# A change to a kernel

A Trainium2 kernel in raw Bass. Each change is traced through the code before it is run; then its result is given, and at the end why.

## The inputs

From the reference program:

~~~python
D_MODEL = 2048
BATCH = 1
SEQ = 256
DEPTH = 2
PLE_DIM = 256
POOL_EXPAND = 2
E_POOL = POOL_EXPAND * D_MODEL
POOL_WINDOWS = (2, 4, 8, 16)
N_POOL_GROUPS = len(POOL_WINDOWS)
G_POOL = E_POOL // N_POOL_GROUPS
N_HEADS = D_MODEL // 128
Q_RANK = 512
KV_RANK = 512
NOPE_DIM = 128
ROPE_DIM = 64
V_DIM = 128
QK_DIM = NOPE_DIM + ROPE_DIM
E_MLA = N_HEADS * V_DIM
ROPE_THETA = 10000.0
Q_BLOCK = 128
SM_SCALE = QK_DIM ** -0.5
NEG_INF = -1e30
EPS = 1e-6
N_POOL_LAYERS = (DEPTH + 1) // 2
N_MLA_LAYERS = DEPTH // 2
MLA_IN_DIM = Q_RANK + KV_RANK + ROPE_DIM + E_MLA
DEPTH_2 = 1
MEM_LEN = 256
HEAD_DIM = 64
A_WIDTH = 3 * D_MODEL // 8
A_HEADS = A_WIDTH // HEAD_DIM
A_PATTERNS = ((128, 1), (512, 4), (2048, 16))
B_WIDTH = D_MODEL // 4
B_HEADS = B_WIDTH // HEAD_DIM
BLOCK_Q = 128
C_HEADS = 4
C_VW = 3 * D_MODEL // 8
C_DV = C_VW // C_HEADS
C_DK = C_DV // 2
C_KW = C_HEADS * C_DK
C_GATE_RANK = 16
C_GATE_TAU = 16.0
C_CHUNK = 64
MIX_WIDTH = A_WIDTH + B_WIDTH + C_VW
def setup_inputs(seed=0):
    out = dict(first_inputs(seed))
    for name, value in second_inputs(seed + 1).items():
        if name != "x":
            out[name + "_2"] = value
    return out
def setup_inputs(seed=0):
    import zlib
    import numpy as np
    out = dict(_drawn_inputs(seed))
    spreads = {}
    factors = {'pool_scale': 2.949,
     'mla_q_norm': 4.87,
     'mla_kv_norm': 3.716,
     'ple_norm': 8.0,
     'mem_norm_2': 8.0,
     'f_bias_2': 64.0,
     'c_gate_b_2': 7.554,
     'c_norm_2': 5.779,
     'norm_cross_2': 8.0,
     'conv_b_2': 38.233,
     'norm_ffn_2': 8.0}
    for name, (base, spread) in spreads.items():
        noise = np.random.default_rng([zlib.crc32(name.encode()), seed]).standard_normal(out[name].shape)
        drawn = base * np.exp(spread * noise) if base else spread * noise
        out[name] = __import__('jax').numpy.asarray(drawn.astype(out[name].dtype))
    for name, factor in factors.items():
        out[name] = (out[name] * factor).astype(out[name].dtype)
    return out
~~~

## The kernel

This version passes the check below. Parts that the changes do not touch are left out, as marked.

~~~python
import math
from collections import defaultdict
from contextlib import ExitStack, contextmanager
import numpy as np
import concourse.bass as bass
from concourse import mybir
F32, F32R, I32 = mybir.dt.float32, mybir.dt.float32r, mybir.dt.int32
ACT = mybir.ActivationFunctionType
ALU = mybir.AluOpType
AXX = mybir.AxisListType.X
D = 2048
T = 256
KT = D // 128
NCH = D // 512
EPS = 1e-6
E_POOL = 4096
WINDOWS = (2, 4, 8, 16)
HEADS = 16
Q_RANK = KV_RANK = 512
NOPE, ROPE, VD = 128, 64, 128
A_W, B_W, C_KW, C_VW = 768, 512, 384, 768
A_H, B_H, C_H, C_DK, C_DV = 12, 8, 4, 96, 192
Z_W = 3 * A_W + 3 * B_W + B_H + 2 * C_KW + 2 * C_VW + 16
Z_QA, Z_KA, Z_VA = 0, A_W, 2 * A_W
Z_QB, Z_KB, Z_VB = 3 * A_W, 3 * A_W + B_W, 3 * A_W + 2 * B_W
Z_FL = 3 * A_W + 3 * B_W
Z_QC = Z_FL + B_H
Z_KC = Z_QC + C_KW
Z_VC = Z_KC + C_KW
Z_RC = Z_VC + C_VW
Z_GL = Z_RC + C_VW
D_FF = 5504
FKT = D_FF // 128
BUCKETS, MAX_DIST = 32, 2048
MASKED = -1e30
MIN_W = (Q_RANK + KV_RANK + ROPE + D) // 7
ZW = 480
Z_COLS = [(c * ZW, min(ZW, Z_W - c * ZW)) for c in range(13)]
Z_ORDER = [12, 8, 9, 10, 11, 0, 1, 2, 3, 4, 5, 6, 7]
HYB_HEADS = A_H + B_H
HYB_UNITS = [3, 3] + [2] * 13 + [0] * (HYB_HEADS + 3 - 15)
OUT_ORDER = [0, 1, 2, 5, 6, 7, 3, 4]
OUT_UNITS = [(0, g) for g in OUT_ORDER[:7]] + [(1, g) for g in OUT_ORDER[:3]] + [(0, OUT_ORDER[7])] + [(1, g) for g in OUT_ORDER[3:]]
assert Z_FL == 8 * ZW and 12 * ZW <= Z_W - 16
RAW, RING, LEAD = 8, 4, 3
LINEARS = [("pool", 160, 24), ("pool_out", 64, 4), ("proj0", 4, 4), ("gate0", 32, 4), ("mla_in", 24, 3), ("uq", 12, 6),
           ("heads", 48, 12), ("mla_out", 32, 4), ("proj1", 4, 4), ("gate1", 32, 4), ("ckv", 8, 1), ("z", 104, 13),
           ("out2", 32, 4), ("cq", 8, 1), ("cv", 8, 1), ("co", 8, 4), ("up", 176, 22), ("down", 90, 4)]
UNITS_END = {n: sum(u for _, u, _ in LINEARS[:k + 1]) for k, (n, _, _) in enumerate(LINEARS)}
CHUNKS_END = {n: sum(c for _, _, c in LINEARS[:k + 1]) for k, (n, _, _) in enumerate(LINEARS)}
TOTAL_UNITS = UNITS_END["down"]
POOL_QUADS = [20, 24, 28]
P0, P1, P2, P3 = ([("plain", c, (k, k + 1)) for k in range(0, 20, 2)] for c in range(NCH))
PQ = [[("quad", n, k)] for n, k in enumerate(POOL_QUADS)]
# ... lines 55 to 69 stand in the diff
    for p, steps in enumerate(pairs):
        for kind, c, kts in steps:
            if kind == "plain":
                loads.append((kts, c))
                released.append(products)
                products += 1
                plain_end[c] = products
            else:
                j1, j2 = (kts, kts + 1), (kts + 2, kts + 3)
                loads += [(j1, 2 * p), (j1, 2 * p + 1), (j2, 2 * p + 1), (j2, 2 * p)]
                released += [products + 3, products + 3, products + 5, products + 6]
                products += 7
                last_quad = products
        quads_end.append(last_quad)
    return loads, released, quads_end, plain_end
SINCE_POOL_OUT = 3 * 2 * len(POOL_QUADS)
POOL_LOADS, POOL_RELEASED, POOL_QUADS_END, POOL_PLAIN_END = quad_tables(UNITS_END["pool"], POOL_OUT, 0)
DOWN_LOADS, DOWN_RELEASED, DOWN_QUADS_END, DOWN_PLAIN_END = quad_tables(UNITS_END["up"], DOWN, SINCE_POOL_OUT)
RELEASED = list(range(UNITS_END["pool"])) + POOL_RELEASED
RELEASED += range(UNITS_END["pool_out"] + SINCE_POOL_OUT, UNITS_END["up"] + SINCE_POOL_OUT)
RELEASED += DOWN_RELEASED
ALL_PRODUCTS = TOTAL_UNITS + SINCE_POOL_OUT + 3 * 2 * len(DOWN_QUADS)
assert len(RELEASED) == TOTAL_UNITS and len(POOL_LOADS) == 64 and len(DOWN_LOADS) == 90
assert POOL_RELEASED[-RAW:] == [UNITS_END["pool_out"] + SINCE_POOL_OUT - RAW + n for n in range(RAW)]
HEAD_CHUNKS = [("gate", 3), ("k", 0), ("v", 0), ("k", 1), ("gate", 4), ("v", 1), ("k", 2), ("gate", 5), ("v", 2),
               ("k", 3), ("v", 3), ("gate", 6)]
BEFORE_HEADS = 3
HEAD_UNITS = {c: UNITS_END["uq"] + sum(8 if kind == "gate" else 2 for kind, _ in HEAD_CHUNKS[:n + 1]) for n, c in enumerate(HEAD_CHUNKS)}
STEP_UNITS = [3, 3] + [2, 3] * 6 + [0] * 4
OUT_STEPS = [0] * 14 + [2, 1, 1, 1]
FIRST_TURN = 11
AFTER_GATES = 14
assert sum(STEP_UNITS) == 36 and len(STEP_UNITS) == len(OUT_STEPS) == HEADS + 2
GATE_FIRST = MIN_W - (Q_RANK + KV_RANK - 2 * MIN_W) - ROPE
GAINS = [("pre0", "pre_norm", 0), ("pre1", "pre_norm", 1), ("ple0", "ple_norm", 0), ("ple1", "ple_norm", 1),
         ("pool_scale", "pool_scale", 0), ("q_norm", "mla_q_norm", 0), ("kv_norm", "mla_kv_norm", 0),
         ("mix", "norm_mix_2", 0), ("cross", "norm_cross_2", 0), ("ffn", "norm_ffn_2", 0), ("mem", "mem_norm_2", None),
         ("conv_b", "conv_b_2", 0), ("conv_w0", "conv_w_2", (0, 0)), ("conv_w1", "conv_w_2", (0, 1)), ("conv_w2", "conv_w_2", (0, 2))]
GAIN_TILES = {"pre0": 16, "pre1": 16, "ple0": 16, "ple1": 16, "pool_scale": 32, "q_norm": 4, "kv_norm": 4, "mix": 16,
              "cross": 16, "ffn": 16, "mem": 16, "conv_b": 43, "conv_w0": 43, "conv_w1": 43, "conv_w2": 43}
GAIN = {name: sum(list(GAIN_TILES.values())[:k]) for k, name in enumerate(GAIN_TILES)}
GAIN_COLS = sum(GAIN_TILES.values())
def laid_out(inputs):
    def features(a):
        return np.ascontiguousarray(a.T.reshape(-1, 128, a.shape[0]).transpose(1, 0, 2))
    columns = []
    for _, name, row in GAINS:
        v = inputs[name] if row is None else inputs[name][row]
        columns.append(np.asarray(v).reshape(-1, 128).T)
    uq = np.asarray(inputs["mla_w_uq"])[0].reshape(Q_RANK, HEADS, NOPE + ROPE)
    ukv = np.asarray(inputs["mla_w_ukv"])[0].reshape(KV_RANK, HEADS, NOPE + VD)
    def parted(w, *parts):
        return np.ascontiguousarray(np.concatenate([w[:, :, p].reshape(w.shape[0], -1) for p in parts], 1)[None])
    x_columns = [columns[0], features(np.asarray(inputs["x"])[0]).reshape(128, KT * T)]
    return {"x_features": np.ascontiguousarray(np.concatenate(x_columns, 1)), "mem_features": features(np.asarray(inputs["mem_2"])[0]),
            "mla_w_uq": parted(uq, slice(NOPE, None), slice(0, NOPE)), "mla_w_ukv": parted(ukv, slice(0, NOPE), slice(NOPE, None)),
            "p_features": np.stack([features(np.asarray(inputs["p"])[n, 0]) for n in range(2)]),
            "gain_columns": np.ascontiguousarray(np.concatenate(columns, 1))}
def shape_constants():
    s, t = np.arange(128)[:, None], np.arange(256)[None, :]
    ident = np.eye(128, dtype=np.float32)
    edge = np.ones((1, 4, 16), np.float32)
    for j, w in enumerate(WINDOWS):
        edge[0, j, :w - 1] = np.float32(w) / np.arange(1, w, dtype=np.float32)
    causal = np.where(s + 128 - t >= 0, 0.0, MASKED).astype(np.float32)
    m = np.arange(384)
    dist = 255 - m
    d = np.maximum(dist, 1).astype(np.float32)
    half = BUCKETS // 2
    large = half + (np.log(d / half) / math.log(MAX_DIST / half) * (BUCKETS - half)).astype(np.int32)
    bucket = np.where(dist < half, dist, np.minimum(large, BUCKETS - 1))
    rel = np.zeros((33, 384), np.float32)
    for c in range(384):
        if dist[c] >= 0:
            rel[bucket[c], c] = 1.0
            kept = int(dist[c] <= 128) + int(dist[c] % 4 == 0) + int(dist[c] % 16 == 0)
            rel[32, c] = np.log(np.float32(kept)) if kept else MASKED
        else:
            rel[32, c] = MASKED
    a, b = np.arange(128)[:, None], np.arange(128)[None, :]
# ... lines 150 to 160 left out
class Tally:
# ... lines 162 to 170 left out
    def slot(self, k=0):
        return (self.n.get("unit", 0) + self.n.get("more", 0) + k) % RING
# ... lines 173 to 182 left out
def units_of(nkt, width=512):
    per = 1024 // width if width < 256 else 2
    return [tuple(range(k, min(k + per, nkt))) for k in range(0, nkt, per)]
def build(nc, a, out):
# ... lines 187 to 189 left out
    def S(name):
        if name not in sems:
            sems[name] = ctx.enter_context(nc.semaphore(name))
        return sems[name]
    base = (nc.sbuf_base + 63) // 64 * 64
    limit = nc.sbuf_usable_end
    def at(name, off, shape, dt=F32):
        size = int(np.prod(shape[1:])) * 4
        assert base + off + size <= limit, (name, base + off + size - limit)
        return nc.alloc_sbuf_tensor_at(name, shape, dt, offset=base + off)[:]
    pos = [0]
    def fixed(name, shape, dt=F32):
        off = pos[0]
        pos[0] += (int(np.prod(shape[1:])) * 4 + 31) // 32 * 32
        return at(name, off, shape, dt)
    raw = fixed("raw", [128, RAW, 1024])
    w_hi = fixed("w_hi", [128, RING, 1024], F32R)
    w_lo = fixed("w_lo", [128, RING, 1024], F32R)
# ... lines 208 to 212 left out
    sums = fixed("square_sums", [128, 16, 2, 4])
# ... lines 214 to 219 left out
    def arena(name, off, shape, dt=F32):
        return at(name, A0 + off, shape, dt)
# ... lines 222 to 277 left out
    relb = arena("rel_bias", 32768, [128, A_H, T])
    Z0 = 32768 + A_H * T * 4
    z = arena("z", Z0, [128, 2, Z_W])
    MIX0 = Z0 + 2 * Z_W * 4
    HQH = [arena(f"hybrid_q_k_split{m}", MIX0 + 12416 + 3072 * m, [128, 2 * T], F32R) for m in range(2)]
    HQL = [arena(f"hybrid_q_lo{m}", MIX0 + 14464 + 3072 * m, [128, T], F32R) for m in range(2)]
    HQK = [arena(f"hybrid_qk_T{n}", MIX0 + 2048 * n, [128, 2, T]) for n in range(2)]
    HLG = [arena(f"hybrid_logits{n}", MIX0 + 4096 + 1536 * n, [128, 384]) for n in range(3)]
    HPT = [arena(f"hybrid_p_T{n}", MIX0 + 8704 + 1536 * n, [128, 3, 128]) for n in range(2)]
    hnmx, hpsm, hprc = (arena(f"hybrid_{n}", MIX0 + 11776 + 32 * k, [128, 4, 2]) for k, n in enumerate(("neg_max", "prob_sum", "prob_scale")))
    lgd = arena("log_decay", 110784, [128, 2, 392])
    la = arena("gate_abs", MIX0, [128, 2, 392])
    lm = arena("gate_min", MIX0 + 3136, [128, 2, 392])
    glt = arena("gl_T", MIX0 + 6272, [17, T])
    w2a = arena("gate_w2", MIX0 + 7296, [17, C_KW])
    trio = arena("running_sum", MIX0 + 8832, [128, 256])
    relone = arena("rel_onehot", MIX0 + 9856, [33, 384])
    relrow = arena("rel_rows", MIX0 + 11392, [A_H, 384])
    reltab = arena("rel_table", MIX0 + 13440, [33, A_H])
    fbias = arena("f_bias", MIX0 + 13504, [128, B_H])
    lf8 = arena("log_forget", MIX0 + 13536, [128, 2, B_H])
    crow, ncrow = junk[0:B_H, 0:256], junk[0:B_H, 256:512]
    Z_LATE = Z0 + 4 * 2 * ZW
    gcum = arena("gla_sums", Z_LATE, [96, C_H * T])
    gdiag = arena("gla_diagonal", Z_LATE + 4096, [128, 128])
    gmask = arena("gla_masks", Z_LATE + 4608, [128, 2, 7, 64])
    cnb = arena("c_norm", Z_LATE + 8192, [128, C_DV])
    gq = arena("gla_q_T", Z_LATE + 4 * Z_W, [96, C_H, T])
    gat = arena("gla_attn", Z_LATE + 4 * Z_W + 4096, [128, 3, C_H, 128])
    assert 8192 + 4 * C_DV <= 6 * ZW * 4 and 4096 + 6144 <= 6 * ZW * 4
    gk, gks = (arena(f"gla_{name}", MIX0 + o, [96, C_H, T]) for o, name in ((0, "k_T"), (12288, "k_decayed")))
    ge = arena("gla_decay", MIX0 + 4096, [96, C_H * T])
    gqs = arena("gla_q_decayed", MIX0 + 8192, [96, C_H, 128])
    gst = arena("gla_two_heads", MIX0 + 12288, [96, 2, T])
    gmv = arena("gla_two_heads_compact", MIX0 + 8192, [96, 2, 2, 128])
    def head_halves(x, lv, second, odd):
        size = T >> lv
        return x.rearrange("p (a b j s) -> p a b j s", b=2, a=2, s=size)[:, :, odd, :, second * (size // 2):(second + 1) * (size // 2)]
    def attn_of(odd):
        return gat[:, 0:2].rearrange("p t (a b) n -> p (t a) b n", b=2)[:, :, odd, :]
    def halves(x, lv, second):
        size = T >> lv
        return x.rearrange("p (j s) -> p j s", s=size)[:, :, second * (size // 2):(second + 1) * (size // 2)]
    oc = arena("gla_out", MIX0, [128, 2, C_H, C_DV])
    osq = arena("gla_squares", MIX0 + 6144, [128, 2, C_H, C_DV])
    cst = arena("gla_stats", MIX0 + 12288, [128, 3, 8])
    cqt = arena("cross_q", 32768, [128, 2, 512])
    cqT = arena("cross_q_T", 36864, [128, 4, T])
    ckT = arena("cross_k_T", 40960, [128, 4, T])
    xm = arena("mem_hi_lo", Z0, [128, KT, 2, T], F32R)
    xmh, xml = xm[:, :, 0, :], xm[:, :, 1, :]
    memf2 = arena("mem_features_again", Z0 + 32768, [128, KT, T])
    assert 32768 + KT * T * 4 <= 2 * Z_W * 4
    CP = [arena(f"cross_p{n}", MIX0 + 2048 * n, [128, 2, T]) for n in range(4)]
    CPT = [arena(f"cross_p_T{n}", MIX0 + 8192 + 2048 * n, [128, 2, T]) for n in range(4)]
    cnmx, cpsm, cprc = (arena(f"cross_{n}", MIX0 + 16384 + 32 * k, [128, 4, 2]) for k, n in enumerate(("neg_max", "prob_sum", "prob_scale")))
    fy = arena("ffn_y", 32768, [128, FKT, T])
    fpart = arena("ffn_lo_part", 109568, [128, 4, T])
    fgr = arena("ffn_gate", 113664, [128, 4, T])
    fcv = arena("ffn_conv", 117760, [128, 4, T])
    frow = arena("ffn_rstd_row", 121856, [128, T])
    diag, fones = junk[:, 0:256].rearrange("p (t n) -> p t n", n=128), junk[:, 256:384]
    fyl = arena("ffn_y_lo", 32768, [128, FKT, T], F32R)
    fyh = arena("ffn_y_hi", 76800, [128, FKT, T], F32R)
    fgain = arena("final_gain", 0, [128, D])
    class Paired:
        def __init__(self, name, y, yh, yl, tiles, sums, sums_hi, sums_lo, quads, steps, loads, quads_end, plain_end, before):
            self.name, self.y, self.yh, self.yl, self.tiles = name, y, yh, yl, tiles
            self.sums, self.sums_hi, self.sums_lo, self.quads = sums, sums_hi, sums_lo, quads
            self.steps, self.loads, self.quads_end, self.plain_end, self.before = steps, loads, quads_end, plain_end, before
        def first_chunk(self):
            return CHUNKS_END[self.name] - NCH
        def set_of(self, c):
            return (self.first_chunk() + c) % 2
        def bank(self, c, tt):
            return ps[:, 4 * (c // 2) + 2 * self.set_of(c) + tt, :]
        def quad_banks(self, p):
            return [ps[:, 4 * (1 - p) + n, :] for n in range(4)]
        def blocks(self, j, tt):
            k0, nq = self.quads[0], len(self.quads)
            y = self.y[:, k0:k0 + 4 * nq, tt * 128:tt * 128 + 128]
# ... lines 359 to 365 stand in the diff
    pool_out = Paired("pool_out", y32, yh, yl, POOL_Y, psums, psums_hi, psums_lo, POOL_QUADS, POOL_OUT, POOL_LOADS,
                      POOL_QUADS_END, POOL_PLAIN_END, 0)
    down = Paired("down", fy, fyh, fyl, DOWN_Y, fsums, fsums_hi, fsums_lo, DOWN_QUADS, DOWN, DOWN_LOADS,
                  DOWN_QUADS_END, DOWN_PLAIN_END, SINCE_POOL_OUT)
    ps = ctx.enter_context(nc.psum_tensor("ps", [128, 8, 512], F32))[:]
    def MM(s, tt):
        return ps[:, 2 * s + tt, :]
    def TB(b):
        return ps[:, 4 + b, :]
    def hi_half(n):
        return ps[:, 4 * n:4 * n + 4, 0:T]
    def lo_half(n):
        return ps[:, 4 * n:4 * n + 4, T:2 * T]
    rel_scratch = nc.dram_tensor("rel_scratch", (A_H, 32, 384), F32, kind="Internal").ap()
    def weights(ap):
        return ap.rearrange("(k p) n -> p k n", p=128)
    w_pool = weights(a["pool_w_in"][0])
    w_group = a["pool_w_group"][0].rearrange("g (k p) n -> p g k n", p=128)
    w_pout = weights(a["pool_w_out"][0])
    w_proj = [weights(a["ple_w_proj"][n]) for n in range(2)]
    w_gate = [weights(a["ple_w_gate"][n]) for n in range(2)]
    w_min = weights(a["mla_w_in"][0])
    w_uq, w_ukv, w_mout = weights(a["mla_w_uq"][0]), weights(a["mla_w_ukv"][0]), weights(a["mla_w_out"][0])
    w_ckv, w_cq, w_co = weights(a["w_ckv_2"][0]), weights(a["w_cq_2"][0]), weights(a["w_co_2"][0])
    w_in2, w_out2 = weights(a["w_in_2"][0]), weights(a["w_out_2"][0])
    w_up, w_down = weights(a["w_up_2"][0]), weights(a["w_down_2"][0])
    def tokens(ap):
        return ap.rearrange("(t p) n -> p t n", p=128)
    UNITS_POOL = 4 * 8 + 2 * 4
    X_PIECES = [0, 2, 4, 8, 12, 16]
    FIRST_UNITS = [(0, 0), (1, 0), (0, 1), (1, 1)] + [(0, u) for u in range(2, KT // 2)] + [(1, u) for u in range(2, KT // 2)]
    X_BEFORE = {(0, 0): 0, (0, 1): 1, (0, 2): 2, (0, 4): 3, (0, 6): 4}
    WB = len(WINDOWS)
    OUT_PIECES = [("gained", 0), ("added", 1024), ("gained", 512), ("added", 1536)]
    def products(eng, linear, more=0):
        eng.wait_ge(S("w_used"), UNITS_END[linear] + RING + more + (0 if linear == "pool" else SINCE_POOL_OUT))
    def evacuated(eng, linear):
        for back in (2, 1):
            c = CHUNKS_END[linear] - back
            eng.wait_ge(S(f"mm_free{c % 2}"), c // 2 + 2)
    def gate_columns_out(eng):
        for n in (CHUNKS_END["ckv"], CHUNKS_END["ckv"] + 1):
            eng.wait_ge(S(f"mm_free{n % 2}"), n // 2 + 2)
    def set_read(eng, n):
        eng.wait_ge(S(f"mm_free{n % 2}"), n // 2 + 2)
    def head_chunk_out(eng, kind, c):
        set_read(eng, CHUNKS_END["uq"] + HEAD_CHUNKS.index((kind, c)))
    def gate_out(eng, hd):
        c = 2 + max(0, -(-(128 * hd + 128 - GATE_FIRST) // MIN_W))
        if c > 2:
            head_chunk_out(eng, "gate", c)
    def z_chunk_out(eng, c):
        set_read(eng, CHUNKS_END["ckv"] + Z_ORDER.index(c))
    def chunk_out(eng, linear, c, of=4):
        n = CHUNKS_END[linear] - of + c
        eng.wait_ge(S(f"mm_free{n % 2}"), n // 2 + 2)
    def banks_read(eng, t):
        for b in range(4):
            eng.wait_ge(S(f"t_free{b}"), (t.n["bank"] - b + 3) // 4 + 1)
    def gated(eng, n, chunks=4):
        eng.wait_ge(S("gated"), 2 + 4 * n + chunks)
    AT = {"mla": 0, "a": 16, "b": 28, "cross": 36}
    def heads_done(eng, before):
        eng.wait_ge(S("at_done"), AT[before] + 4)
    block = ctx.enter_context(nc.Block())
    @block.sync
    def _(sp):
        t = Tally()
        def unit(src, kts, width):
            slot = t.n.get("unit", 0) % RAW
            sp.wait_ge(S("w_lo"), t.product(1))
            if t.reg is not None:
                sp.sem_inc(S("units_begun"), 1)
            n = len(kts) * width
            dst = raw[:, slot, 0:n].rearrange("p (k n) -> p k n", n=width)
            sp.dma_start(dst, src).then_inc(S(f"raw_full{slot}"), 16)
            t.add("unit")
        def chunk(w, nkt, col, width=512):
            for kts in units_of(nkt, width):
                unit(w[:, kts[0]:kts[-1] + 1, bass.ds(col, width)], kts, width)
# ... lines 446 to 530 left out
    def _(pe):
        t = Tally()
        pe.sem_inc(S("w_used"), RING)
# ... lines 534 to 561 left out
        def chunk_units(xhi, xlo, nkt, width=512, ready=None, order=None, first=True):
# ... lines 563 to 567 left out
            for kts in units:
# ... lines 569 to 581 left out
                last.then_inc(S("w_used"), 1)
# ... lines 583 to 590 left out
        def feature_units(xs, nkt, banks, width=512, ready=None, first=True, halved=False):
# ... lines 592 to 594 left out
            for kts in units:
# ... lines 596 to 613 left out
                last.then_inc(S("w_used"), 1)
# ... lines 615 to 622 left out
        def pair_units(xhi, xlo, nkt, width=512, ready=None):
# ... lines 624 to 626 left out
            for kts in units:
# ... lines 628 to 639 left out
                last.then_inc(S("w_used"), 1)
# ... lines 641 to 681 left out
        def split_ready(name, before=0):
# ... lines 683 to 730 left out
        def paired(x, split, pairs_read, ending=()):
            def pair(p):
# ... lines 733 to 737 left out
                def y_ready(k):
                    if p == 0:
                        piece = [n for n, tiles in enumerate(x.tiles) if tiles != "sums" and tiles[0] <= k < tiles[1]][0]
# ... lines 741 to 745 left out
                def plain(c, kts):
# ... lines 747 to 754 left out
                    last.then_inc(S("w_used"), 1)
                    t.add("unit")
                def block(dst, name, yh_, yl_, final=False):
# ... lines 758 to 761 left out
                    last.then_inc(S("w_used"), 1)
# ... lines 763 to 778 left out
                def turned_ending(c):
                    for tt in range(2):
                        tok = slice(tt * 128, tt * 128 + 128)
                        for m, k in enumerate(ending):
# ... lines 783 to 786 left out
                            if tt == 1:
                                last.then_inc(S("w_used"), 1)
# ... lines 789 to 796 left out
                for kind, c, kts in steps:
# ... lines 798 to 802 left out
                    else:
                        if c == 0 and p == 0:
                            pe.wait_ge(S(split), x.tiles.index("sums") + 1)
# ... lines 806 to 1055 left out
        def z_head(hd):
            return (hd * 64, Z_KA + hd * 64, Z_VA + hd * 64) if hd < A_H else tuple(c + (hd - A_H) * 64 for c in (Z_QB, Z_KB, Z_VB))
# ... lines 1058 to 1242 left out
        paired(down, "fy_lo", 2, [kts[0] for _, _, kts in DOWN[1][-RING:]])
        assert t.n["unit"] == TOTAL_UNITS and t.n["chunk"] == CHUNKS_END["down"], t.n
    @block.scalar
    def _(act):
        t = Tally()
        def hi(k):
            for _ in range(k):
                u = t.n.get("unit", 0)
                if t.reg is not None or u < TOTAL_UNITS:
# ... lines 1252 to 1254 left out
                    act.wait_ge(S("w_used"), t.product(1))
                    act.activation(w_hi[:, t.slot(), :], raw[:, slot, :], ACT.Copy).then_inc(S("w_hi"), 1)
                t.add("unit")
        def chunk(units):
# ... lines 1259 to 1261 left out
            act.wait_ge(S("w_used"), t.product(RING - LEAD))
# ... lines 1263 to 1283 left out
        def group(g, g0=None, src=None, slot=None, features=None):
# ... lines 1285 to 1288 left out
            if src is not None:
                c, tt = g // 2, g % 2
                square(src[:, tt, c * 512:(c + 1) * 512], sums[:, slot, tt, c:c + 1])
# ... lines 1292 to 1305 left out
        def first_chunk(g0=None, src=None, slot=None, features=None, early=0, ready=None, begun=0):
# ... lines 1307 to 1318 left out
            if src is not None:
                act.wait_ge(S("junk_written"), t.at("junk"))
                act.sem_inc(S(f"sums{slot}"), 1)
# ... lines 1322 to 1324 left out
            act.wait_ge(S("w_used"), t.product(RING - LEAD))
# ... lines 1326 to 1374 left out
        def lo_part_out(banks, dst=part, nt=4):
            t.add("chunk")
            act.wait_ge(S("w_used"), t.product(RING - LEAD))
# ... lines 1378 to 1389 left out
        def product_hi(src):
            cols = src.shape[-1]
            act.wait_ge(S("w_used"), t.product(1))
# ... lines 1393 to 1450 left out
        act.wait_ge(S("w_used"), RING + UNITS_END["pool"] - 8)
# ... lines 1452 to 1461 left out
        def mixer_chunk(s, slot, c):
            for tt in range(2):
                square(MM(s, tt), sums[:, slot, tt, c:c + 1])
            read_out(s, lambda tt: outt[:, tt, c * 512:(c + 1) * 512])
        def layer_end(n, slot, next_groups):
            root(slot)
            for c in range(NCH):
                if c:
                    s = chunk(1)
                else:
                    s = t.n["chunk"] % 2
                    t.add("chunk")
                    act.wait_ge(S("w_used"), t.product(RING - LEAD + 1))
# ... lines 1475 to 1487 left out
        def square_mixed(c):
            chunk_out(act, "pool_out", c)
            for tt in range(2):
                square(outt[:, tt, c * 512:(c + 1) * 512], sums[:, 1, tt, c:c + 1])
# ... lines 1492 to 1527 left out
        def latent(s, tt, c0, c1, col, slot, part):
            square(MM(s, tt)[:, c0:c1], sums[:, slot, tt, part:part + 1], rstd[:, 3, tt:tt + 1], c1 - c0)
# ... lines 1530 to 1575 left out
        def head_out(kind, c):
            n = CHUNKS_END["uq"] + HEAD_CHUNKS.index((kind, c))
            act.wait_ge(S("w_used"), RING + HEAD_UNITS[kind, c] + SINCE_POOL_OUT)
# ... lines 1579 to 1635 left out
        def out_first():
# ... lines 1637 to 1641 left out
            act.wait_ge(S("w_used"), t.product(RING - LEAD))
# ... lines 1643 to 1649 left out
        def gate1_units(g):
            products(act, "gate1", g - 7)
# ... lines 1652 to 1862 left out
        def square_out(c):
            chunk_out(act, "down", c)
            for tt in range(2):
                square(h[:, tt, c * 512:(c + 1) * 512], sums[:, 12, tt, c:c + 1])
            act.wait_ge(S("junk_written"), t.at("junk"))
            act.sem_inc(S("squared_out"), 1)
        def y_hi(n):
            if DOWN_Y[n] == "sums":
                act.wait_ge(S("y_pairs"), 15)
                for m in range(3):
                    last = act.activation(fsums_hi[m], fsums[:, m], ACT.Copy)
                last.then_inc(S("fy_hi"), 1)
            else:
                k = slice(*DOWN_Y[n])
# ... lines 1877 to 1893 left out
        assert t.n["unit"] == UNITS_END["up"] + 6, t.n
        for n, (kind, _, kts) in enumerate(DOWN[0]):
            if n >= 6:
                step_hi(kind, kts)
            if n in DOWN_Y_STEPS:
                y_hi(DOWN_Y_STEPS[n])
        for n, (kind, _, kts) in enumerate(DOWN[1]):
# ... lines 1901 to 1907 left out
        for tt in range(2):
            act.wait_ge(S("last_added"), tt + 1)
            square(h[:, tt, 1536:2048], sums[:, 12, tt, 3:4])
            act.wait_ge(S("junk_written"), t.at("junk"))
            act.wait_ge(S("last_mean_square"), 1)
            act.activation(rt[:, 12, tt:tt + 1], sums[:, 12, tt, 3:4], ACT.Sqrt, scale=1.0 / D, bias=ms[:, 12, tt:tt + 1])\
# ... lines 1914 to 1920 left out
    def _(dve):
# ... lines 1922 to 1970 left out
        def y_sum(x, n, sem, before):
            s3, s2, s4 = (x.sums[:, m] for m in range(3))
# ... lines 1973 to 1983 left out
        def columns_out(x, dst, c):
            dve.wait_ge(S("quads_read"), (2 if x is down else 0) + c // 2 + 1)
            dve.wait_ge(S("w_used"), RING + x.plain_end[c])
# ... lines 1987 to 1990 left out
        def chunk(units):
# ... lines 1992 to 1994 left out
            dve.wait_ge(S("w_used"), t.product(RING - LEAD))
# ... lines 1996 to 2048 left out
        def mean(slot, width, cols=NCH):
            link(dve.reduce_sum(ms[:, slot, :], sums[:, slot, :, 0:cols], AXX))
# ... lines 2051 to 2055 left out
        def norm(slot, width=D):
            dve.wait_ge(S(f"sums{slot}"), 1)
# ... lines 2058 to 2164 left out
        def y_lo(n):
            dve.wait_ge(S("y_hi"), n + 1)
            if POOL_Y[n] == "sums":
# ... lines 2168 to 2246 left out
        def layer_end(n, slot, mixer, *next_groups):
# ... lines 2248 to 2273 left out
            for c in range(NCH):
# ... lines 2275 to 2280 left out
                dve.wait_ge(S("w_used"), t.product(RING - LEAD))
# ... lines 2282 to 2314 left out
        def quads_mixed(p, n):
            e1, e5, e6, e7 = pool_out.quad_banks(p)
            o1, o2 = ([outt[:, tt, c * 512:c * 512 + 512] for c in (2 * p, 2 * p + 1)] for tt in range(2))
            if n == 0:
                dve.wait_ge(S("w_used"), RING + POOL_QUADS_END[p])
# ... lines 2320 to 2747 left out
        def y_lo(n):
            dve.wait_ge(S("fy_hi"), n + 1)
            if DOWN_Y[n] == "sums":
                for m in range(3):
                    last = dve.tensor_tensor(fsums_lo[:, m], fsums[:, m], fsums_hi[m].bitcast(F32), ALU.subtract)
            else:
                k = slice(*DOWN_Y[n])
                last = dve.tensor_tensor(fyl[:, k, :], fy[:, k, :], fyh[:, k, :].bitcast(F32), ALU.subtract)
            last.then_inc(S("fy_lo"), 1)
        conv(4, 0)
        lo(1)
        silu_by_rstd(4)
        lo(2)
        up_sum(fpart, 1, 4)
        lo(1)
        y_out(4, 0)
        lo(7)
        gate_sum(4)
        with dve.Fori(0, 8) as g, t.loop(g, 8, unit=16, chunk=2, chain=7, conv=1, pair=1, part=2):
            lo(1)
            conv(4, g * 4 + 4)
            lo(2)
            silu_by_rstd(4)
            lo(2)
            up_sum(fpart, 1, 4)
            lo(1)
            y_out(4, g * 4 + 4)
            lo(7)
            gate_sum(4)
        lo(1)
        conv(4, 36)
        lo(2)
        y_lo(0)
        silu_by_rstd(4)
        lo(2)
        up_sum(fpart, 1, 4)
        lo(1)
        y_out(4, 36)
        lo(2)
        y_lo(1)
        lo(3)
        y_lo(2)
        lo(2)
        gate_sum(3)
        lo(1)
        conv(3, 40)
        lo(2)
        silu_by_rstd(3)
        lo(2)
        up_sum(fpart, 1, 3)
        y_out(3, 40)
        products(dve, "up")
        y_sum(down, 0, "y_pairs", 11)
        lo(1)
        y_sum(down, 1, "y_pairs", 11)
        lo(1)
        y_sum(down, 2, "y_pairs", 11)
        lo(1)
        y_sum(down, 3, "y_pairs", 11)
        def quads_out(p, n):
            e1, e5, e6, e7 = down.quad_banks(p)
            h1, h2 = ([h[:, tt, c * 512:c * 512 + 512] for c in (2 * p, 2 * p + 1)] for tt in range(2))
            if n == 0:
                dve.wait_ge(S("w_used"), RING + DOWN_QUADS_END[p])
                step(dve.tensor_copy(dsum, e1))
                dve.tensor_tensor(h1[0], h1[0], e1, ALU.add)
                stepped()
                step(dve.tensor_tensor(dsum, dsum, e6, ALU.add))
            elif n == 1:
                stepped()
                step(dve.tensor_tensor(h2[0], h2[0], dsum, ALU.add))
                step(dve.tensor_tensor(dsum, dsum, e5, ALU.add))
            elif n == 2:
                stepped()
                dve.tensor_tensor(h1[1], h1[1], dsum, ALU.add)
                step(dve.tensor_tensor(h2[1], h2[1], dsum, ALU.add))
            else:
                stepped()
                dve.tensor_tensor(h2[0], h2[0], e7, ALU.add)
                dve.tensor_tensor(h2[1], h2[1], e7, ALU.add).then_inc(S("quads_read"), 1)
        assert t.n["unit"] == UNITS_END["up"] + 6, t.n
        for n, (kind, _, kts) in enumerate(DOWN[0]):
            if n >= 6:
                step_lo(kind, kts)
            if n == 6:
# ... lines 2833 to 2840 stand in the diff
                columns_out(down, h, 1)
            if n == 3:
                columns_out(down, h, 0)
            if 23 <= n <= 23 + 3:
                quads_out(1, n - 23)
            if n == 23 + 4:
                columns_out(down, h, 2)
        t.add("chunk", 3)
        cols = slice(1536, 2048)
        dve.wait_ge(S("final_gain_in"), 16)
        dve.wait_ge(S("final_gained"), NCH - 1)
        link(dve.reduce_sum(ms[:, 12, :], sums[:, 12, :, 0:3], AXX))
        dve.tensor_scalar(ms[:, 12, :], ms[:, 12, :], 1.0 / D, EPS, ALU.mult, ALU.add).then_inc(S("last_mean_square"), 1)
        def last_columns(tt):
            if tt == 0:
                dve.wait_ge(S("down_half"), 1)
            else:
                dve.wait_ge(S("w_used"), RING + ALL_PRODUCTS)
            dve.tensor_tensor(h[:, tt, cols], h[:, tt, cols], down.bank(NCH - 1, tt), ALU.add).then_inc(S("last_added"), 1)
        last_columns(0)
        for tt in range(2):
            dve.wait_ge(S("last_root"), tt + 1)
            dve.reciprocal(rstd[:, 12, tt:tt + 1], rt[:, 12, tt:tt + 1]).then_inc(S("last_rstd"), 1)
            dve.wait_ge(S("last_rstd"), tt + 1)
            dst = h[:, tt, 1024:1536]
            dve.tensor_scalar(dst, dst, rstd[:, 12, tt:tt + 1], None, ALU.mult).then_inc(S("final_added_out"), 1)
            if tt == 0:
                last_columns(1)
            dst = h[:, tt, cols]
            dve.scalar_tensor_tensor(dst, dst, rstd[:, 12, tt:tt + 1], fgain[:, cols], ALU.mult, ALU.mult).then_inc(S("final_added_out"), 1)
    @block.gpsimd
    def _(pool):
        t = Tally()
        def load(dst, src, sem):
            pool.dma_start(dst, src).then_inc(S(sem), 16)
        def layer_end(n):
            if n == 0:
                products(pool, "pool", 8)
            else:
                heads_done(pool, "a")
            load(pgain, a["post_norm"][n:n + 1, :].broadcast_to([128, D]), "post_gain_in")
            pool.wait_ge(S("post_gain_in"), 16 * (n + 1))
            for m in range(NCH):
                c = m if n else (1, 0, 2, 3)[m]
                if n == 0:
                    pool.wait_ge(S("squared_out"), m + 1)
                else:
                    chunk_out(pool, "mla_out", c)
                if n == 1 and c == 0:
                    load(memf, a["mem_features"], "mem_in")
                    load(memt, tokens(a["mem_2"][0]), "mem_in")
                cols = slice(c * 512, c * 512 + 512)
                for tt in range(2):
                    last = pool.tensor_tensor(outt[:, tt, cols], outt[:, tt, cols], pgain[:, cols], ALU.mult)
                last.then_inc(S("post_gained"), 1)
        pool.wait_ge(S("x_hi"), KT // 2)
        load(edge.rearrange("p w n -> p (w n)"), a["c_edge"].broadcast_to([128, 64]), "edge_in")
        load(gain[:, KT:], a["gain_columns"][:, KT:], "gains_in")
        load(ident, a["c_ident"], "ident_in")
        load(causal, a["c_causal"], "causal_in")
        load(posi, a["positions"].rearrange("o (t p) -> p (o t)", p=128), "pos_in")
        load(freqs, a["c_freq"].broadcast_to([128, 32]), "pos_in")
        load(pfeat, a["p_features"][0], "ple_in")
        pool.wait_ge(S("x_squared"), 1)
        for tt in range(2):
            load(h[:, tt, :], a["x"][0, tt * 128:(tt + 1) * 128, :], "h_in")
        layer_end(0)
        products(pool, "proj0")
        heads_done(pool, "a")
        load(pfeat, a["p_features"][1], "ple_in")
        layer_end(1)
        gated(pool, 1)
        pool.memset(reltab, 1.0).then_inc(S("ones_set"), 1)
        pool.memset(glt, 1.0).then_inc(S("ones_set"), 1)
        load(relone, a["c_rel"], "rel_tables")
        pool.wait_ge(S("ones_set"), 2)
        load(reltab[0:BUCKETS, :], a["rel_table_2"], "rel_tables")
        load(w2a[0:16, :], a["c_gate_w2_2"][0], "hyb_in")
        load(w2a[16:17, :], a["c_gate_b_2"], "hyb_in")
        load(fbias, a["f_bias_2"].broadcast_to([128, B_H]), "hyb_in")
        load(trio, a["c_trio"], "hyb_in")
        pool.wait_ge(S("rel_out"), 16)
        for s in range(4):
            load(relb[32 * s:32 * s + 32], bass.AP(tensor=rel_scratch.tensor, offset=127 - 32 * s, ap=[[383, 32], [32 * 384, A_H], [1, 256]]), "rel_in")
        load(gdiag, a["c_masks"][:, 0:128], "gla_in")
        load(gmask.rearrange("p r l n -> p (r l n)"), a["c_masks"][:, 128:1024], "gla_in")
        load(cnb, a["c_norm_2"].broadcast_to([128, C_DV]), "gla_in")
        pool.wait_ge(S("gla_in"), 48)
        pool.wait_ge(S("rc_silu"), 1)
        mc8 = z[:, :, Z_RC:Z_RC + C_VW].rearrange("p t (h n) -> p t h n", n=C_DV)
        for tt in range(2):
            last = pool.tensor_tensor(mc8[:, tt], mc8[:, tt], cnb.unsqueeze(1).broadcast_to([128, C_H, C_DV]), ALU.mult)
        last.then_inc(S("rc_gate"), 1)
        for b in range(B_H):
            q, k = HQK[b % 2][:, 0, :], HQK[b % 2][:, 1, :]
            pool.wait_ge(S("at_S"), AT["b"] + b - 1)
            load(q[65:66, :], crow[b:b + 1, :], f"rows_in{b % 2}")
            load(k[64:65, :], ncrow[b:b + 1, :], f"rows_in{b % 2}")
            if b < 2:
                load(q[64:65, :], a["c_ones"][:, 0:T], f"rows_in{b % 2}")
                load(k[65:66, :], a["c_ones"][:, 0:T], f"rows_in{b % 2}")
        pool.wait_ge(S("mix_T"), len(OUT_ORDER) + 1)
        load(memf2, a["mem_features"], "mem_again")
        products(pool, "up")
        load(fgain, a["norm_final_2"].unsqueeze(0).broadcast_to([128, D]), "final_gain_in")
        pool.wait_ge(S("final_gain_in"), 16)
        for n, c in enumerate((1, 0, 2)):
            pool.wait_ge(S("squared_out"), NCH + n + 1)
            cols = slice(c * 512, c * 512 + 512)
            for tt in range(2):
                last = pool.tensor_tensor(h[:, tt, cols], h[:, tt, cols], fgain[:, cols], ALU.mult)
            last.then_inc(S("final_gained"), 1)
    ctx.close()
_INS = ["x", "positions", "post_norm", "pool_w_in", "pool_w_group", "pool_w_out", "mla_w_in",
        "mla_w_uq", "mla_w_ukv", "mla_w_out", "ple_w_gate", "ple_w_proj", "mem_2",
        "rel_table_2", "norm_final_2", "w_in_2", "f_bias_2", "c_gate_w2_2", "c_gate_b_2",
        "c_norm_2", "w_out_2", "w_cq_2", "w_ckv_2", "w_co_2", "w_up_2", "w_down_2"]
def kernel(**inputs):
    import concourse.bacc as bacc
    from concourse.bass_utils import run_bass_kernel_spmd
    nc = bacc.Bacc("TRN2", target_bir_lowering=False, num_devices=1)
    given = {name: np.ascontiguousarray(inputs[name]) for name in _INS}
    given.update(laid_out(inputs))
    given.update({f"c_{name}": value for name, value in shape_constants().items()})
    arrays = {f"in_{name}": value for name, value in given.items()}
    aps = {name: nc.dram_tensor(f"in_{name}", value.shape, mybir.dt.from_np(value.dtype), kind="ExternalInput").ap()
           for name, value in given.items()}
    out = nc.dram_tensor("out_0", (1, T, D), F32, kind="ExternalOutput").ap()
    build(nc, aps, out)
    r = run_bass_kernel_spmd(nc, [arrays], core_ids=[0])
    return r.results[0]["out_0"]
~~~

## The check

Each version is built for the chip and then run in the instruction-level simulator with its race detector on. The run must end, and the outputs must be finite and agree with the reference within bounds. A version can fail by a data race, a semaphore race, a deadlock, NaN or inf, wrong values, a read of memory that it has not written, or a refusal by the build. The simulator fills memory that was never written with NaN and refuses most reads of bytes that still belong to an earlier tile.

## Change 1, to the kernel above

~~~diff
--- before.py
+++ after.py
@@ -55,15 +55,15 @@
 POOL_OUT = [P0[:9] + P1[:1] + PQ[0] + P1[1:4] + PQ[1] + P1[4:7] + PQ[2] + P1[7:] + P0[9:],
             P2[:4] + PQ[0] + P2[4:7] + PQ[1] + P2[7:9] + P3[:1] + PQ[2] + P2[9:] + P3[1:]]
 POOL_Y = [(0, 4), (4, 8), (8, 12), (12, 20), (20, 24), "sums", (24, 28), (28, 32)]
-DOWN_QUADS = [24, 28, 32, 36]
-DOWN_WHOLE = [tuple(range(k, min(k + 2, FKT))) for k in (*range(0, 24, 2), 40, 42)]
-DOWN_ENDING = DOWN_WHOLE[:11] + [(k,) for k in (22, 23, 40, 41, 42)]
+DOWN_QUADS = [20, 24, 28, 32, 36]
+DOWN_WHOLE = [tuple(range(k, min(k + 2, FKT))) for k in (*range(0, 20, 2), 40, 42)]
+DOWN_ENDING = DOWN_WHOLE[:9] + [(k,) for k in (18, 19, 40, 41, 42)]
 D0, D1, D2, D3 = ([("plain", c, kts) for kts in (DOWN_ENDING if c == NCH - 1 else DOWN_WHOLE)] for c in range(NCH))
 DQ = [[("quad", n, k)] for n, k in enumerate(DOWN_QUADS)]
-DOWN = [D0[:10] + DQ[0] + D1[:4] + DQ[1] + D1[4:8] + DQ[2] + D1[8:12] + DQ[3] + D1[12:] + D0[10:],
-        D2[:4] + DQ[0] + D2[4:8] + DQ[1] + D2[8:12] + DQ[2] + D3[:4] + DQ[3] + D2[12:] + D3[4:]]
-DOWN_Y_STEPS = {6: 3, 7: 4, 11: 5, 13: 6, 17: 7, 22: 8}
-DOWN_Y = [(0, 8), (8, 16), (16, 24), (24, 28), "sums", (28, 32), (32, 36), (36, 40), (40, 43)]
+DOWN = [D0[:10] + DQ[0] + D1[:3] + DQ[1] + D1[3:6] + DQ[2] + D1[6:8] + DQ[3] + D1[8:10] + DQ[4] + D1[10:] + D0[10:],
+        D2[:3] + DQ[0] + D2[3:6] + DQ[1] + D2[6:9] + DQ[2] + D3[:3] + DQ[3] + D3[3:6] + DQ[4] + D2[9:] + D3[6:]]
+DOWN_Y_STEPS = {6: 3, 7: 4, 11: 5, 15: 6, 17: 7, 19: 8, 22: 9}
+DOWN_Y = [(0, 8), (8, 16), (16, 20), (20, 24), "sums", (24, 28), (28, 32), (32, 36), (36, 40), (40, 43)]
 def quad_tables(first_unit, pairs, before):
     loads, released, quads_end, plain_end = [], [], [], {}
     products = first_unit + before
@@ -359,7 +359,7 @@
             return y.rearrange("p (q j k) n -> p q j k n", q=nq, j=2)[:, :, j]
     nq = len(DOWN_QUADS)
     fsums, fsums_lo = (arena(name, 8192, [128, 3, nq, 2, 128], dt) for name, dt in (("ffn_y_sums", F32), ("ffn_y_sums_lo", F32R)))
-    fsums_hi = [arena(f"ffn_y_sums_hi{n}", 8192 + (3 + n) * 1024 * nq, [128, nq, 2, 128], F32R) for n in range(3)]
+    fsums_hi = [arena(f"ffn_y_sums_hi{n}", off, [128, nq, 2, 128], F32R) for n, off in enumerate((23552, 109568, 114688))]
     psums, psums_lo = (arena(name, 81920, [128, 3, 3, 2, 128], dt) for name, dt in (("pool_y_sums", F32), ("pool_y_sums_lo", F32R)))
     psums_hi = [arena(f"pool_y_sums_hi{n}", off, [128, 3, 2, 128], F32R) for n, off in enumerate((91136, 94208, 106496))]
     dsum = arena("down_sum", 120832, [128, 512])
@@ -2833,8 +2833,10 @@
                 dve.wait_ge(S("y_pairs"), 15)
             if n in DOWN_Y_STEPS:
                 y_lo(DOWN_Y_STEPS[n])
-            if 28 <= n <= 28 + 3:
-                quads_out(0, n - 28)
+            if n >= 27:
+                quads_out(0, n - 27)
+        for n in (2, 3):
+            quads_out(0, n)
         for n, (kind, _, kts) in enumerate(DOWN[1]):
             step_lo(kind, kts)
             if n == 0:
~~~

### Trace

1. The hunks, in diff order.
   - `DOWN_QUADS` gains 20, so there are five quads. `DOWN_WHOLE`, `DOWN_ENDING`, `DOWN`, `DOWN_Y_STEPS` and `DOWN_Y` are reshaped. They drive the units, the product counts and the pieces of `fy_hi`/`fy_lo`.
   - `fsums_hi` gets explicit arena offsets 23552, 109568 and 114688, with `nq` = 5.
   - In DVE's pair 0 loop, `quads_out(0, ·)` moves to n >= 27, and calls for n = 2, 3 follow the loop.

2. Unit counts. `DOWN_WHOLE` holds 10 + 2 = 12 entries. `DOWN_ENDING` holds 9 + 5 = 14 and covers tiles 0..19 and 40..42. Plain units are 3·12 + 14 = 50, and quads load 2·5·4 = 40, which makes 90. `len(DOWN_LOADS) == 90` holds, and "down" in `LINEARS` stays at 90. The build assertion is met.

3. Step lists. Pair 0 is D0[:10] at n = 0..9, Q0 at 10, D1 at 11..13, Q1 at 14, D1 at 15..17, Q2 at 18, D1 at 19..20, Q3 at 21, D1 at 22..23, Q4 at 24, D1[10:] at 25..26 and D0[10:] at 27..28. That is 29 steps. `n >= 27` yields calls 0 and 1, and the following loop gives 2 and 3. Each of the four runs once, in order. Pair 1 has 3+1+3+1+3+1+3+1+3+1+3+8 = 31 steps, n = 0..30. Its `23 <= n <= 26` and `n == 27` conditions all occur.

4. Are the quad banks still read only after the quads end? `quads_out(0, 0)` waits `w_used >= RING + DOWN_QUADS_END[0]`, and the table is recomputed. The last quad is n = 24, so DVE at n = 27 does not wait on something it must itself feed later. Closed by that wait.

5. Pieces of y. `DOWN_Y` has ten entries covering 0..43 without a gap, with "sums" at index 4. Steps {6:3, 7:4, 11:5, 15:6, 17:7, 19:8, 22:9} give indices 3..9, while 0..2 are written earlier. Quad 1 (tiles 24..27, n = 14) needs index 5, issued at 11. Quad 2 (28..31, n = 18) needs index 6, issued at 15. Quad 3 (n = 21) needs index 7, at 17, and quad 4 (n = 24) needs index 8, at 19. Tiles 40..42 are in D1[10:] at n = 25, and index 9 comes at 22. No deadlock shows here.

6. Bytes of the sums. `fsums` is 3·5·2·128·4 = 15360 bytes, arena 8192..23552. Each `fsums_hi` is 5·2·128·4 = 5120 bytes. `fsums_hi[0]` takes 23552..28672, below `fy` at 32768, so it is clear. `fsums_hi[1]` takes 109568..114688, and `fsums_hi[2]` takes 114688..119808. `dsum` starts at 120832, above both.

7. What else lives at 109568..119808? `fpart` (109568), `fgr` (113664) and `fcv` (117760) are the up phase's buffers. The sums are written only after `act.wait_ge(S("y_pairs"), 15)`, and DVE makes those `y_sum` calls after its last `y_out(3, 40)`. Those three buffers are dead by then.

8. `fyh = arena("ffn_y_hi", 76800, [128, FKT, T], F32R)` spans 43·256·4 = 44032 bytes, arena 76800..120832. Tile k begins at 76800 + 1024k. Tile 32 begins at 109568 and tile 37 at 114688. So `fsums_hi[1]` is exactly `fyh` tiles 32..36, and `fsums_hi[2]` is tiles 37..41, one tile per quad. The old placement ended at 8192 + 6·4096 = 32768 and did not touch `fyh`.

9. Are `fyh` tiles 32..41 really written while the sums are live? ACT's `y_hi` body for plain pieces is cut off after `k = slice(*DOWN_Y[n])`. DVE's matching line `dve.tensor_tensor(fyl[:, k, :], fy[:, k, :], fyh[:, k, :].bitcast(F32), ALU.subtract)` reads `fyh` for every such piece after `fy_hi`, so ACT must fill it. Index 4 (sums) is written at step 7. Indices 7 (32..35), 8 (36..39) and 9 (40..42) follow at steps 17, 19 and 22. Quads 2, 3 and 4 of pair 0 and all five quads of pair 1 come after step 17 and need the sums.

10. Does something order these writes after PE's reads? Step 17 first: ACT has split the product for n = 17, whose ring slot was used four products earlier, by quad 1's seventh product. Quad 1's reads are therefore finished. Quad 2 then reads `fsums_hi[1]` with tile 34 in the place of its sum, while `fsums_lo` still holds the residue of the real sum. This is wrong data even where it is ordered.

11. Step 19: let quad 2's products be q..q+6, and n = 19's product q+7. With `RING` = 4, ACT's `act.wait_ge(S("w_used"), t.product(1))` covers completion through q+3. `y_hi(8)` then writes tiles 36..39, and tile 39 is quad 2's slice of `fsums_hi[2]` (37 + 2). Which product reads that slice? The PE block lines are left out. From `y_sum`, index 2 is `s4`. The released table `products + 3, products + 3, products + 5, products + 6` keeps the (j2, 2p+1) block until product q+5, after the two j1 blocks are finished at q+3. In the seven-product scheme that block multiplies the fourth sum alone; if the slot is kept for that product, the reader is most likely q+5, beyond the q+3 that ACT has waited for.

12. The same holds at step 22. `y_hi(9)` writes tiles 40..42, and tile 40 is quad 3's slice of `fsums_hi[2]`, with only quad 3's first four products known complete. The engines run independently unless a semaphore orders them, as the Trainium skill's architecture overview says. The copy into a `fyh` region not previously read by PE has no visible wait on those later products.

13. Weighing. The aliasing of `fsums_hi[1]` and `fsums_hi[2]` with `fyh` tiles 32..41 is certain from the printed offsets. It would give finite wrong values at the end. The unordered ACT write against PE's reads of `fsums_hi[2]` at steps 19 and 22, if the reader is q+5, is met during the run, before any comparison of outputs. The forecast is a data race, with wrong values as the alternative should the hidden product order place the `s4` product early.

Verdict before the run: it fails with a data race (chance of passing: 3 in 100).

### Result

The version read memory that it had not written, or went out of bounds.

~~~text
RuntimeError: Attempt to read data for sbuf tensor ffn_y_sums_hi1_197 (id: 154) accessed memory that's potentially conflicting with
  - ffn_y_hi_192 (line 199, 
~~~

## Why change 1 failed

Another version passed the same check. Against the failing version:

~~~diff
--- before.py
+++ after.py
@@ -358,8 +358,8 @@
             y = self.y[:, k0:k0 + 4 * nq, tt * 128:tt * 128 + 128]
             return y.rearrange("p (q j k) n -> p q j k n", q=nq, j=2)[:, :, j]
     nq = len(DOWN_QUADS)
-    fsums, fsums_lo = (arena(name, 8192, [128, 3, nq, 2, 128], dt) for name, dt in (("ffn_y_sums", F32), ("ffn_y_sums_lo", F32R)))
-    fsums_hi = [arena(f"ffn_y_sums_hi{n}", off, [128, nq, 2, 128], F32R) for n, off in enumerate((23552, 109568, 114688))]
+    fsums, fsums_lo = (arena(name, 0, [128, 3, nq, 2, 128], dt) for name, dt in (("ffn_y_sums", F32), ("ffn_y_sums_lo", F32R)))
+    fsums_hi = [arena(f"ffn_y_sums_hi{n}", (3 + n) * 1024 * nq, [128, nq, 2, 128], F32R) for n in range(3)]
     psums, psums_lo = (arena(name, 81920, [128, 3, 3, 2, 128], dt) for name, dt in (("pool_y_sums", F32), ("pool_y_sums_lo", F32R)))
     psums_hi = [arena(f"pool_y_sums_hi{n}", off, [128, 3, 2, 128], F32R) for n, off in enumerate((91136, 94208, 106496))]
     dsum = arena("down_sum", 120832, [128, 512])
@@ -2841,7 +2841,7 @@
             step_lo(kind, kts)
             if n == 0:
                 columns_out(down, h, 1)
-            if n == 3:
+            if n == 2:
                 columns_out(down, h, 0)
             if 23 <= n <= 23 + 3:
                 quads_out(1, n - 23)
@@ -2943,7 +2943,7 @@
                 load(k[65:66, :], a["c_ones"][:, 0:T], f"rows_in{b % 2}")
         pool.wait_ge(S("mix_T"), len(OUT_ORDER) + 1)
         load(memf2, a["mem_features"], "mem_again")
-        products(pool, "up")
+        pool.wait_ge(S("w_used"), RING + DOWN_QUADS_END[1])
         load(fgain, a["norm_final_2"].unsqueeze(0).broadcast_to([128, D]), "final_gain_in")
         pool.wait_ge(S("final_gain_in"), 16)
         for n, c in enumerate((1, 0, 2)):
~~~

The explicit offset 109568 puts `fsums_hi[1]` at arena bytes 109568..114688. `fyh` starts at 76800 with 1024 bytes per tile, so those bytes are its tiles 32..36. The sums are piece 4 of `DOWN_Y`, split at step 7. Piece 7, tiles (32, 36), is split at step 17, after which the first four slices belong to `ffn_y_hi`. Quad 2 stands at n = 18 and needs slice 2, now tile 34. A read under `ffn_y_sums_hi1` meets bytes last written under `ffn_y_hi`, which is the refusal stated in the check and in the message. The message names both tensors but not the reader; a product of quad 2 is likely.

Hunk 1 cures it: sums at 0..15360 and high parts at 15360..30720, below `fy` at 32768. This overlaps `fgain` at 0..8192, so hunk 3 is its needed companion: the gain load now waits for `RING + DOWN_QUADS_END[1]` instead of `products(pool, "up")`. Starting at 8192, the same 30720 bytes would have ended at 38912. Hunk 2 does not touch these bytes: pair 1's first quad now stands at n = 3, in banks that hold columns 0 and 1, and `columns_out(down, h, 0)` moves from after that quad's `step_lo` to before it. The trace never compared the two; whether the old order would block cannot be told, since PE's waits are left out and no run isolates it.

A chip has no tensor names, but the later quads would multiply one tile's high part where a sum's belongs. The code's addresses settle that those products are wrong there (not run).

The trace in hindsight. Steps 8 to 10 had the cause: "Quad 2 then reads `fsums_hi[1]` with tile 34 in the place of its sum". Step 13 went wrong in ranking "The unordered ACT write against PE's reads of `fsums_hi[2]` at steps 19 and 22" first and treating the overwritten read as wrong values seen only at the end. The check says that the simulator refuses most reads of bytes holding another tile, and here the certain clobber stops the run at the read. By the trace's own order quad 2 is n = 18, before step 19.

Step 11's race rested on "most likely q+5", a guess about product order; no run shows it. Step 10 also miscounts: n = 17 lies three products after quad 1's seventh, so a wait four back covers only the sixth, and "Quad 1's reads are therefore finished" does not follow. The passing version lacks the overlap, since its `fsums_hi` lies below `fy`.

To carry over. When a buffer is moved to a fixed offset, list each tensor over those bytes and every write under the other name before the last read. If such a write certainly comes first, forecast this checker's refusal at the read ahead of a race that depends on guessed product order.
